# A change to a kernel

A Trainium2 kernel in raw Bass. Each change is traced through the code before it is run; then its result is given, and at the end why.

## The inputs

From the reference program:

~~~python
D_MODEL = 1024
BATCH = 1
SEQ = 512
DEPTH = 2
CHUNK = 64
HEAD_DIM = 64
ATT_HEADS = 6
ATT_WIDTH = ATT_HEADS * HEAD_DIM
ATT_LEFT_CHUNKS = 8
ATT_BAND = (ATT_LEFT_CHUNKS + 1) * CHUNK
REL_CLIP = 128
CONV_WIDTH = D_MODEL // 4
CONV_KERNEL = 31
RET_HEADS = 6
RET_WIDTH = RET_HEADS * HEAD_DIM
D_MIX = ATT_WIDTH + CONV_WIDTH + RET_WIDTH
D_IN = 3 * ATT_WIDTH + 2 * CONV_WIDTH + 4 * RET_WIDTH
SPLITS = (ATT_WIDTH, 2 * ATT_WIDTH, 3 * ATT_WIDTH,
          3 * ATT_WIDTH + 2 * CONV_WIDTH,
          3 * ATT_WIDTH + 2 * CONV_WIDTH + RET_WIDTH,
          3 * ATT_WIDTH + 2 * CONV_WIDTH + 2 * RET_WIDTH,
          3 * ATT_WIDTH + 2 * CONV_WIDTH + 3 * RET_WIDTH)
D_FF = 4 * D_MODEL
ROPE_BASE = 10000.0
EPS = 1e-6
NEG_INF = -1e30
DEPTH_2 = 1
N_HEADS = 8
V_DIM = 2 * HEAD_DIM
ROPE_THETA = 10000.0
Q_BLOCK = 128
SSM_GROUP = 16
SSM_GROUPS = 32
SSM_WIDTH = SSM_GROUP * SSM_GROUPS
SSM_STATE = 64
DT_MIN = 0.001
DT_MAX = 0.1
D_FF_2 = 2816
CONV_WIDTH_2 = 3
def setup_inputs(seed=0):
    out = dict(first_inputs(seed))
    for name, value in second_inputs(seed + 1).items():
        if name != "x":
            out[name + "_2"] = value
    return out
def setup_inputs(seed=0):
    import zlib
    import numpy as np
    out = dict(_drawn_inputs(seed))
    spreads = {}
    factors = {'norm_mlp_pre': 2.988,
     'norm_mlp_post': 3.139,
     'conv_ln_g': 3.327,
     'conv_ln_b': 3.584,
     'norm1_gain_2': 8.0,
     'q_norm_gain_2': 8.0,
     'k_norm_gain_2': 8.0,
     'lambda_q1_2': 8.0,
     'lambda_k1_2': 8.0,
     'lambda_q2_2': 64.0,
     'lambda_k2_2': 64.0,
     'subln_gain_2': 28.855,
     'ssm_a_re_2': 64.0,
     'ssm_a_im_2': 64.0,
     'ssm_log_dt_2': 64.0,
     'ssm_b_re_2': 64.0,
     'ssm_b_im_2': 64.0,
     'ssm_c_re_2': 64.0,
     'ssm_c_im_2': 64.0,
     'b_glu_2': 36.384,
     'norm2_gain_2': 7.668,
     'conv_b_2': 7.76}
    for name, (base, spread) in spreads.items():
        noise = np.random.default_rng([zlib.crc32(name.encode()), seed]).standard_normal(out[name].shape)
        drawn = base * np.exp(spread * noise) if base else spread * noise
        out[name] = __import__('jax').numpy.asarray(drawn.astype(out[name].dtype))
    for name, factor in factors.items():
        out[name] = (out[name] * factor).astype(out[name].dtype)
    return out
~~~

## The kernel

This version passes the check below. Parts that the changes do not touch are left out, as marked.

~~~python
import itertools
from contextlib import ExitStack
import numpy as np
import concourse.bass as bass
from concourse import mybir
ALU = mybir.AluOpType
ACT = mybir.ActivationFunctionType
AX_X = mybir.AxisListType.X
F32 = mybir.dt.float32
F32R = mybir.dt.float32r
P = 128
T = 512
NT = T // P
D = 1024
KD = D // P
EPS = 1e-6
DEPTH = 2
HD = 64
# ... lines 19 to 26 left out
UNIT = 2048
# ... lines 28 to 32 left out
N_UP2 = D_FF_2 // G2
# ... lines 34 to 47 left out
for _name, _w in (("g0", KD), ("g2", KD), ("qg", 1), ("kg", 1), ("subln", 1), ("a_re", NS), ("a_im", NS),
                  ("log_dt", NS), ("d", 4), ("b_glu", 4), ("conv", N_UP2 * 16)):
# ... lines 50 to 52 left out
IN_GROUPS = [("cu", 3 * W3, 2 * CW, 4), ("aq", 0, W3, 3), ("ak", W3, W3, 3), ("av", 2 * W3, W3, 0),
# ... lines 54 to 69 left out
U_SECOND = 2 * (1 + 4 + 2 + 2 + 2 + 2 + 2) + 1 + 2 + 3 * N_UP2
# ... lines 71 to 104 left out
def apart(eng, sem, value, seen):
    eng.wait_ge(sem, value)
    eng.sem_inc(seen, 1)
# ... lines 108 to 124 left out
    passes(eng, c, (n - 3) // 2, per, body)
    body((n - 3) // 2)
    down(n - 1, 0)
def mlp_steps(eng, c, step, last):
    passes(eng, c, N_UP - 2, PER_STEP, step)
    last()
def half_slot(w, n):
    return w[n // 2][:, n % 2 * SW * 2:(n % 2 + 1) * SW * 2].rearrange("p (k n) -> p k n", k=2)
def quarter(raw, n):
    return raw[:].rearrange("p (k n) -> p k n", k=2)[:, :, n * SW:(n + 1) * SW]
def build(nc, a, out):
    with ExitStack() as ctx:
        m = memory(nc)
        m.bank = [ctx.enter_context(nc.psum_tensor(f"bank{i}", [P, T], F32)) for i in range(4)]
        m.quad = ctx.enter_context(nc.psum_tensor("bank4", [P, 4, T], F32))
        m.bank += [m.quad[:, i, :] for i in range(4)]
        m.x_park = nc.dram_tensor("x_park", (P, NT * D), F32, kind="Internal").ap()
        m.bias_table = nc.dram_tensor("bias_table", (DEPTH, 6, P * N_BIAS), F32, kind="Internal").ap()
        s = {name: ctx.enter_context(nc.semaphore(name)) for name in SEMAPHORES}
        block = ctx.enter_context(nc.Block())
        @block.sync
        def _(sp):
            loads(sp, a, m, s, out)
        @block.gpsimd
        def _(pool):
            low_parts(pool, m, s)
        @block.tensor
        def _(pe):
            products(pe, m, s)
        @block.scalar
        def _(act):
            functions(act, a, m, s)
        @block.vector
        def _(dve):
            arithmetic(dve, m, s)
SEMAPHORES = [
    "x_loaded0", "x_loaded1", "x_loaded2", "x_loaded3", "x_loaded4", "x_loaded5", "x_loaded6", "x_loaded7",
    "stored",
    "const_loaded", "tmul_loaded", "cmat_loaded",
    "f_clear",
    "d_loaded0", "d_loaded1", "hid_ready", "h_sum", "t_made", "q_lo", "p_hi",
    "table_made",
    "layer_loaded",
    "rope_loaded", "decay_loaded",
    "eps_loaded",
    "bias_loaded",
    "table_loaded",
    "x_parked", "x_back",
    "taps_clear", "u_ready", "spread", "kernel_made", "glu_done",
    "arena_free",
    "w_loaded0", "w_loaded1",
    "w_hi",
    "split_ready",
    "slot_seen", "scores_seen",
    "half_done",
    "squares_made", "squares_added", "rstd",
    "post_squared", "post_summed", "post_rooted", "diag_made",
    "act_hi", "act_lo",
    "x_new", "f_done",
    "x_kept",
    "lo_piece",
    "eps_row",
    "gate_sig", "in_ready", "in_scaled",
    "conv_step",
    "act_step", "dve_step",
    "table_scaled",
    "rotated", "swapped0", "swapped1",
    "probs", "probs_scaled",
    "rough_root",
    "centred", "squared", "normed", "silu",
    "h_hi", "h_lo",
    "param_act", "param_dve",
    "trig_ready",
    "craw_loaded", "ctab_made",
    "turned",
    "pool_step",
    "skip_added",
    "gate_ready",
    "probs_turned", "att_turned",
    "state_ready",
# ... lines 205 to 211 stand in the diff
    "result_ready",
] + [f"full{i}" for i in range(8)] + [f"free{i}" for i in range(8)]
class Memory:
    pass
def memory(nc):
    top = [nc.sbuf_base]
    def put(name, shape, dt=F32, at=None):
        size = 4 * int(np.prod(shape[1:]))
        if at is None:
            at = (top[0] + 63) // 64 * 64
            top[0] = at + size
        assert at + size <= nc.sbuf_usable_end, (name, at + size, nc.sbuf_usable_end)
        return nc.alloc_sbuf_tensor_at(name, shape, dt, offset=at)
    m = Memory()
    m.act_hi = put("act_hi", [P, KD, T], F32R)
    m.act_lo = put("act_lo", [P, KD, T], F32R)
    m.w_hi = [put(f"w_hi{i}", [P, UNIT], F32R) for i in range(2)]
    m.w_lo = [put(f"w_lo{i}", [P, UNIT], F32R) for i in range(2)]
    arena = (top[0] + 63) // 64 * 64
    top[0] = arena + ARENA_KB * 1024
    m.x = put("x", [P, KD, T])
    x_at = top[0] - 4 * NT * D
    m.raw = [put(f"raw{i}", [P, UNIT]) for i in range(2)]
    m.cmat = put("cmat", [P, 5, P])
    m.ident, m.avg256, m.blk64, m.avg128, m.rot = (m.cmat[:, i, :] for i in range(5))
    m.rope = put("rope", [P, 2, T])
    m.cos, m.sin = m.rope[:, 0, :], m.rope[:, 1, :]
    m.lcol = put("lcol", [P, N_LC])
    m.q_scale = put("q_scale", [P, 2, 8, NT], at=top[0] - 4 * N_LC)
    m.scol = put("scol", [P, N_SC])
    m.kcol = put("kcol", [P, 3])
    m.eps, m.half_pi, m.per_d = (m.kcol[:, i:i + 1] for i in range(3))
    m.small = put("small", [P, 56])
    m.tmul = put("tmul", [P, TURN_A + TURN_B])
    m.std, m.rstd_post, m.rstd = m.small[:, 0:4], m.small[:, 4:8], m.small[:, 8:12]
    m.nmax, m.rowsum, m.rcp = m.small[:, 12:16], m.small[:, 16:20], m.small[:, 20:24]
    m.lam = m.small[:, 24:32]
    m.eps_col = m.small[:, 32:36]
    m.half_sums, m.post_sum, m.post_std = m.small[:, 40:48], m.small[:, 48:52], m.small[:, 52:56]
    m.par = put("par", [P, N_PAR, NS])
    m.rrow = put("rrow", [P, T])
    m.sin_t, m.cos_t = (put(f"turn_table{i}", [P, NS, TURN_A + TURN_B]) for i in range(2))
    top[0] = (top[0] + 63) // 64 * 64
    m.gate = put("gate", [P, 4, T])
    late_at = top[0]
    top[0] += 4 * 4 * T
    assert top[0] <= nc.sbuf_usable_end, top[0]
    def ar(name, shape, kb, dt=F32):
        assert kb * 1024 + 4 * int(np.prod(shape[1:])) <= ARENA_KB * 1024, name
        return put(name, shape, dt, at=arena + int(kb * 1024))
    m.squares = [ar(f"squares{i}", [P, T], 4 + 2 * i) for i in range(4)]
    m.sums = ar("sums", [P, T], 12)
    m.diag = ar("diag", [P, NT, P], 30)
    m.unused = ar("unused", [P, T], 28)
    m.f = ar("f", [P, KD, T], 40)
    m.qT = ar("qT", [P, B3, T], 0)
    m.kT = ar("kT", [P, B3, T], 6)
    m.v = ar("v", [P, NT, W3], 12)
    m.rqT = ar("rqT", [P, B3, T], 18)
    m.rkT = ar("rkT", [P, B3, T], 24)
    m.rv = ar("rv", [P, NT, W3], 30)
    m.gT = ar("gT", [P, B3, T], 36)
    m.decay = ar("decay", [P, 6, T], 42)
    m.btab = ar("btab", [P, 6, T], 54)
    m.ypad = ar("ypad", [P, CB, TAPS - 1 + T], 66)
    m.conv = ar("conv", [P, CB, T], 70.5)
    m.sig = ar("sig", [P, 2, T], 74.5)
    m.pr = ar("pr", [P, 4, T], 78.5)
    m.pt = ar("pt", [P, 3, T], 86.5)
    m.h_hi = [ar(f"h_hi{i}", [P, 4, T], 16 * i, F32R) for i in range(2)]
    m.h_lo = [ar(f"h_lo{i}", [P, 4, T], 8 + 16 * i, F32R) for i in range(2)]
    m.q_hi = ar("q_hi", [P, 7, 2, T // 2], 0, F32R)
    m.q_lo = ar("q_lo", [P, 7, 2, T // 2], 14, F32R)
    m.w_sum = [ar(f"w_sum{i}", [P, 2, SW], 58 + 4 * i) for i in range(4)]
    m.l_hi = [ar(f"l_hi{i}", [P, T], 58 + 4 * i, F32R) for i in range(4)]
    m.l_lo = [ar(f"l_lo{i}", [P, T], 60 + 4 * i, F32R) for i in range(4)]
    m.act2 = ar("act2", [P, 4, T], 74)
    m.h_sum = ar("h_sum", [P, 2, T // 2], 82)
    m.both_first = ar("both_first", [P, T], 56)
    m.hid = ar("hid", [P, 4, T], 72)
    m.hid2 = ar("hid2", [P, 2, T], 80)
    m.q2 = ar("q2", [P, KD, T], 0)
    m.k2 = ar("k2", [P, KD, T], 16)
    m.a_hi = ar("a_hi", [P, KD, T], 16, F32R)
    m.a_lo = ar("a_lo", [P, KD, T], 0, F32R)
    m.lam4 = ar("lam4", [P, 4, HD], 64)
# ... lines 298 to 315 left out
    m.partner = [ar(f"partner{i}", [P, T], 68 + 2 * i) for i in range(2)]
# ... lines 317 to 331 left out
def loads(sp, a, m, s, out):
# ... lines 333 to 338 left out
    def load(*parts, loaded="w_loaded"):
# ... lines 340 to 342 left out
        for to, of in parts:
            sp.dma_start(to(m.raw[slot]), of).then_inc(s[f"{loaded}{slot}"], 16)
        if beside:
            beside.pop(0)()
    def into(k, width, lo=0, n=None):
        return lambda r: r[:, 0:k * width].rearrange("p (k n) -> p k n", k=k)[:, :, lo:lo + (n or width)]
# ... lines 349 to 353 left out
    def layer(l):
# ... lines 355 to 362 left out
        for g, (_, c0, n, _) in enumerate(IN_GROUPS):
# ... lines 364 to 390 left out
    for to, of in ((m.b_pow[:, 0], a["bmat"]), (m.braw[:], a["braw"]), (m.rope[:], a["rope2"]),
                   (m.lam4[:].rearrange("p r d -> p (r d)"), a["lam4"].to_broadcast([P, 4 * HD]))):
        sp.dma_start(to, of).then_inc(s["table_loaded"], 16)
# ... lines 394 to 408 left out
    def up(g, _):
        for r in range(0, D, KU * P):
            load(*[(into(KU, GROUP, i * G2, G2), rows(a["w_up_2"], 0, r, KU, g * G2 + i * D_FF_2, G2)) for i in range(2)])
    def down(g, _):
        load(*[(into(2, D, i * GROUP, GROUP), rows(a["w_down_2"], 0, g * G2, 2, i * GROUP, GROUP)) for i in range(2)])
    mlp_order(sp, c, up, down, N_UP2, PER_PASS_2)
# ... lines 415 to 418 left out
def low_parts(pool, m, s):
    c = Counts()
    unit = [0]
    pool.sem_inc(s["split_ready"], 2)
# ... lines 423 to 440 left out
    def factor_lo(n, of):
        pool.wait_ge(s["w_hi"], c.up("w_hi"))
        pool.tensor_tensor(half_slot(m.w_lo, n), of, half_slot(m.w_hi, n).bitcast(F32), ALU.subtract).then_inc(s["q_lo"], 1)
        c.up("q_lo")
    def raw_free():
        pool.wait_ge(s["q_lo"], c.at("q_lo"))
        pool.sem_inc(s["split_ready"], 1)
    def mlp_step(beside=(), last=False):
# ... lines 449 to 462 left out
        lo()
        next(iter(beside), None)
    def lo(n=UNIT):
        slot = unit[0] % 2
        unit[0] += 1
        pool.wait_ge(s["w_hi"], c.up("w_hi"))
        pool.tensor_tensor(m.w_lo[slot][:, 0:n], m.raw[slot][:, 0:n], m.w_hi[slot][:, 0:n].bitcast(F32),
                           ALU.subtract).then_inc(s["split_ready"], 1)
    def pair(_):
        lo()
        lo()
# ... lines 474 to 486 left out
    def pre_norm(beside=()):
        lo()
# ... lines 489 to 501 left out
    def output_tables():
# ... lines 503 to 508 left out
        link(pool.tensor_tensor(c_re, re, wide(C_RE), ALU.mult))
        link(pool.tensor_tensor(t, im, wide(C_IM), ALU.mult))
        yield
        link(pool.tensor_tensor(c_re, c_re, t, ALU.subtract))
        link(pool.tensor_tensor(c_mi, im, wide(C_RE), ALU.mult))
        yield
        link(pool.tensor_tensor(t, re, wide(C_IM), ALU.mult))
        link(pool.tensor_tensor(c_mi, c_mi, t, ALU.add))
        yield
        link(pool.tensor_tensor(c_mi, m.zero[:].rearrange("p (n o) -> p n o", o=1).to_broadcast([P, NS, 32]), c_mi, ALU.subtract))
        for j in range(SUB):
            to_re, to_mi = (m.ctab[i][:, j + 1] if j < SUB - 1 else m.ctab_end[i][:] for i in range(2))
            yield
            link(pool.tensor_tensor(to_re, c_re, wide(POW_RE + j), ALU.mult))
            link(pool.tensor_tensor(t, c_mi, wide(POW_IM + j), ALU.mult))
            yield
            link(pool.tensor_tensor(to_re, to_re, t, ALU.add))
            link(pool.tensor_tensor(to_mi, c_mi, wide(POW_RE + j), ALU.mult))
            yield
            link(pool.tensor_tensor(t, c_re, wide(POW_IM + j), ALU.mult))
            link(pool.tensor_tensor(to_mi, to_mi, t, ALU.subtract))
        pool.sem_inc(s["ctab_made"], 1)
    def turns(b):
        shape = [P, 4, TURN_A, TURN_B]
        wide = lambda x: x[:].rearrange("p (s a b) -> p s a b", s=4, a=TURN_A)
        sin, cos, both = wide(m.sin_n[b]), wide(m.cos_n[b]), wide(m.both if b else m.both_first)
        of = slice(4 * b, 4 * b + 4)
        (sa, sb), (ca, cb) = ((x[:, of, 0:TURN_A].rearrange("p s (a o) -> p s a o", o=1).to_broadcast(shape),
                               x[:, of, TURN_A:].rearrange("p s (o b) -> p s o b", o=1).to_broadcast(shape)) for x in (m.sin_t, m.cos_t))
        if b == 0:
            pool.wait_ge(s["trig_ready"], 2)
        if b == 3:
            pool.wait_ge(s["x_parked"], 16)
        pool.tensor_tensor(sin, sa, cb, ALU.mult)
        link(pool.tensor_tensor(both, ca, sb, ALU.mult))
        yield
        link(pool.tensor_tensor(sin, sin, both, ALU.add))
        pool.tensor_tensor(cos, ca, cb, ALU.mult)
        yield
        link(pool.tensor_tensor(both, sa, sb, ALU.mult))
        link(pool.tensor_tensor(cos, cos, both, ALU.subtract))
        pool.sem_inc(s["turned"], 1)
    def whole(steps):
        for _ in steps:
            pass
    def layer(l):
        widths = [KU * n for _, _, n, _ in IN_GROUPS for _ in range(2)]
        for i, n in enumerate(widths[3:]):
            lo(n)
            if i == 2:
                scale_rows(m.qT[:])
            if i == 4:
                scale_rows(m.kT[:])
        lo()
        scale_rows(m.gT[:])
        tables = itertools.chain(output_tables(), turns(0)) if l == DEPTH - 1 else iter(())
        for steps in (0, 2, 2, 4):
            lo()
            for _ in range(steps):
                next(tables, None)
        pre_norm(tables)
        lo_quarters(4)
        lo()
        next(tables, None)
        if l < DEPTH - 1:
            mlp_steps(pool, c, lambda g: mlp_step(), lambda: mlp_step(last=True))
        else:
            for g in range(N_UP - 1):
                mlp_step(tables, g == N_UP - 2)
            whole(tables)
        lo_pieces()
        pre_norm()
        lo()
    lo_pieces()
    add_squares(1, 2)
    lo()
    add_squares(3, 4, 5, 6)
    lo()
    for l in range(DEPTH):
        layer(l)
# ... lines 589 to 603 stand in the diff
    add_squares(1, 2, 3)
    lo()
    add_squares(4, 5, 6)
    lo()
    left = 3 * N_UP2 - 3
    for _ in range(left % 2):
        lo()
    passes(pool, c, left // 2, PER_PAIR, pair)
def products(pe, m, s):
    c = Counts()
    bank = m.bank
    unit = [0]
    between = []
    for i in range(8):
        pe.sem_inc(s[f"free{i}"], 1)
    c.up("split_ready", 2)
    def fill(b):
        pe.wait_ge(s[f"free{b}"], c.up(f"free{b}"))
    def emptied(*banks):
        for b in banks:
            pe.wait_ge(s[f"free{b}"], c.at(f"free{b}") + 1)
    def next_unit():
        pe.wait_ge(s["split_ready"], c.up("split_ready"))
        unit[0] += 1
        return (unit[0] - 1) % 2
    def accumulate(b, o, pairs, first, last, end):
        steps = [(k, i) for k in pairs for i in range(3)]
        if first:
            fill(b)
        for n, ((lh, ll, rh, rl), i) in enumerate(steps):
            mm = pe.matmul(o, ll if i == 2 else lh, rl if i == 1 else rh,
                           start=first and n == 0, stop=last and n == len(steps) - 1)
        if last:
            mm.then_inc(s[f"full{b}"], 1)
        elif end:
            mm.then_inc(s["half_done"], 1)
        if between:
            between.pop(0)()
    def weights(slot, ku, n):
        return tuple(w[slot][:, 0:ku * n].rearrange("p (k n) -> p k n", k=ku) for w in (m.w_hi, m.w_lo))
    def parts_ready():
        pe.wait_ge(s["act_lo"], c.up("act_lo", KU))
    def feature_major(nb, units=2, n=GROUP, first_bank=0, ah=m.act_hi, al=m.act_lo, ku=KU, parts=1, first=None, ready=None, skip=0, to=None):
        to = to or range(first_bank, first_bank + nb)
        for u in range(skip, units):
            if ready:
                ready()
            uh, ul = first if first and u == 0 else (ah, al)
            wh, wl = weights(next_unit(), ku, n * parts)
            for part in range(parts):
                for b in range(nb):
                    cols = slice(part * n + b * P, part * n + (b + 1) * P)
                    accumulate(to[b], bank[to[b]][:],
                               [(wh[:, k, cols], wl[:, k, cols], uh[:, u * ku + k, :], ul[:, u * ku + k, :]) for k in range(ku)],
                               u == 0, u == units - 1, b == nb - 1)
    def token_major(n, to=(0, 1, 2, 3), skip=0):
        for u in range(skip, 2):
            wh, wl = weights(next_unit(), KU, n)
            for t in range(NT):
                tt = slice(t * P, (t + 1) * P)
                accumulate(to[t], bank[to[t]][:, 0:n], [(m.act_hi[:, u * KU + k, tt], m.act_lo[:, u * KU + k, tt], wh[:, k, :], wl[:, k, :])
                                                for k in range(KU)], u == 0, u == 1, t == NT - 1)
    def out_piece(b, wh, wl):
        tt = slice(b * P, (b + 1) * P)
        accumulate(b, bank[b][:], [(m.act_hi[:, k, tt], m.act_lo[:, k, tt], wh[:, k, :], wl[:, k, :]) for k in range(KU)],
                   True, False, b == 3)
    def mean_columns(b):
        fill(b)
        pe.wait_ge(s["squares_added"], c.up("squares_added", KD - 2))
        pe.wait_ge(s["squares_made"], c.up("squares_made", KD))
        for t in range(NT):
            for part, x in enumerate((m.sums, m.squares[(KD - 1) % 4])):
                mm = pe.matmul(bank[b][:, t:t + 1], x[:, t * P:(t + 1) * P], m.per_d, start=(part == 0), stop=(part == 1))
        mm.then_inc(s[f"full{b}"], 1)
    def spread_rows(b, column):
        fill(b)
        pe.wait_ge(s["cmat_loaded"], 16)
        pe.wait_ge(s["rstd"], c.up("rstd"))
        for t in range(NT):
            mm = pe.matmul(bank[b][:, t * P:(t + 1) * P], column[:, t:t + 1].to_broadcast([P, P]), m.ident, start=True, stop=True)
# ... lines 684 to 700 left out
    def busy(n):
        emptied(1)
        for _ in range(n):
# ... lines 704 to 736 left out
    def head(h):
        return slice(HD * (h % 2), HD * (h % 2) + HD)
    def retention():
        for i in range(RETENTION_STEPS):
            if LAG <= i < PAIR_STEPS + LAG:
# ... lines 742 to 746 left out
                for comp in range(2):
                    h = 2 * p + comp
                    mm = pe.matmul(bank[b][head(h), j * P:T], m.rv[:, j, h * HD:(h + 1) * HD], m.pr[:, 2 * (i % 2) + comp, 0:T - j * P],
# ... lines 750 to 763 left out
    def attention(i):
# ... lines 765 to 774 left out
        if valued(i) is not None:
# ... lines 776 to 780 left out
            for kc in range(t + 1):
                for comp in range(2):
                    h = 2 * p + comp
                    mm = pe.matmul(bank[7][head(h), t * P:(t + 1) * P], m.v[:, kc, h * HD:(h + 1) * HD],
# ... lines 785 to 843 left out
    def last_down():
        def tile(i, u, k):
            t, half = divmod(i, 2)
            cols, tt = slice(half * SW, (half + 1) * SW), slice(t * P, (t + 1) * P)
# ... lines 848 to 870 left out
    def layer(l):
# ... lines 872 to 884 left out
        between.extend([lambda g=g, steps=steps: slot(g, steps) for g, _, _, steps, _ in attention_slots()])
        for name, _, n, nb in IN_GROUPS:
# ... lines 887 to 906 left out
    for _ in range(BUSY[2]):
# ... lines 908 to 976 left out
    def k_mean(j):
# ... lines 978 to 982 left out
        pe.matmul(bank[7][:], m.e_mean[0:HD, :], m.e_parts[0:HD, :], start=False, stop=True).then_inc(s["full7"], 1)
    def hook(p):
# ... lines 985 to 991 left out
        for n in jobs_at(p, ROWS_AT):
            q_rows(n)
        for n in jobs_at(p, COLUMNS_AT):
            q_columns(n)
        for j in jobs_at(p, K_AT):
# ... lines 997 to 1015 left out
    def gate_piece(n):
        blk, half = gate_part(n)
# ... lines 1018 to 1021 left out
        accumulate(blk % 2, bank[blk % 2][:], [(wh[:, k, cols], wl[:, k, cols], m.act_hi[:, k, :], m.act_lo[:, k, :])
                                               for k in range(half * KU, (half + 1) * KU)], half == 0, half == 1, False)
# ... lines 1024 to 1027 left out
    pe.wait_ge(s["q_ready"], c.up("q_ready", 2 * KD))
    n_steps = N_HEADS * NT
    for i in range(n_steps + 4):
        if i < n_steps:
            h, t = divmod(i, NT)
            for comp in range(2):
                half = slice(HD * comp, HD * comp + HD)
                one(4 + comp, m.q2[half, h, t * P:(t + 1) * P], m.k2[half, h, 0:(t + 1) * P], bank[4 + comp][:, 0:(t + 1) * P])
# ... lines 1036 to 1070 left out
    mlp_order(pe, c, up, down, N_UP2, PER_PASS_2)
# ... lines 1072 to 1077 left out
TURN_BANKS, O_MEAN = (6, 3), (2,) * (N_HEADS - 1) + (5,)
ATT_STEPS = N_HEADS * NT + 9
GATE_STEPS = [*range(28), 29, 31, 33, 34]
def gate_part(n):
    unit, part = divmod(n, 4)
    within, half = divmod(part, 2) if n < 28 else (part % 2, part // 2)
    return 2 * unit + within, half
# ... lines 1085 to 1094 left out
def attention_slots():
    slots, p = [], 0
    for g, (_, _, _, nb) in list(enumerate(IN_GROUPS))[4:]:
# ... lines 1098 to 1142 left out
PARTNER_AT = (6, 7, 10, 11, 14, 15, 18, 19, 21, 23, 24, 26, 29, 34, 36, 40)
ROTATE_AT = (8, 9, 12, 13, 16, 17, 20, 21)
def jobs_at(p, at):
    return [n for n, q in enumerate(at) if q == p]
# ... lines 1147 to 1158 left out
def state_step(p):
    return [(block, steps.index(p)) for block, steps in enumerate(STATES_AT) if p in steps]
def functions(act, a, m, s):
# ... lines 1162 to 1184 left out
    def hi(done=None, n=UNIT, dmas=1):
# ... lines 1186 to 1188 left out
        if done == "half":
# ... lines 1190 to 1219 left out
    def post_root(lo, hi):
        act.wait_ge(s["post_summed"], c.up("post_summed"))
        act.activation(m.post_std[:, lo:hi], m.post_sum[:, lo:hi], ACT.Sqrt, scale=1.0 / D, bias=m.eps).then_inc(s["post_rooted"], 1)
# ... lines 1223 to 1236 left out
    def block(k, of, gain):
        copy_hi(m.act_hi[:, k, :], of, scale=gain(k))
    def keep(k):
# ... lines 1240 to 1243 left out
        act.sem_inc(s[f"free{b}"], 1)
        square(k, m.x[:, k, :])
    def pre_norm(gain, next_unit):
        for k in range(KD):
            act.wait_ge(s["x_new"], c.up("x_new"))
            block(k, bank[NEW_POST[k % 4]][:], gain)
# ... lines 1250 to 1257 left out
    def first_norm(gain):
# ... lines 1259 to 1280 left out
        hi("half")
# ... lines 1282 to 1287 left out
    def copy_hi(to, of, name="act_hi", **kw):
        act.activation(to, of, ACT.Copy, **kw).then_inc(s[name], 1)
        c.up(name)
    def empty(name, b):
# ... lines 1292 to 1296 left out
        else:
            evac(to, {"aq": m.qT, "ak": m.kT, "rq": m.rqT, "rk": m.rkT, "rg": m.gT}[name][:, b, :], scale=-1.0 if name == "aq" else 1.0)
            if name in ("aq", "ak", "rg") and b == B3 - 1:
                freed(to)
                act.sem_inc(s["in_ready"], 1)
# ... lines 1302 to 1321 left out
    def attention(i):
        if attended(i) is not None:
            evac(7, m.qT[:, attended(i), :])
        if turned(i):
# ... lines 1326 to 1329 left out
            act.sem_inc(s["free6"], 1)
# ... lines 1331 to 1372 left out
    def swap_halves(n):
        x, half = (m.rqT[:, n, :] if n < B3 else m.rkT[:, n - B3, :]), HD // 2
        if n >= 2:
            act.wait_ge(s["rotated"], c.at("rotated") + n - 1)
        for r in range(0, P, half):
            of = r + half if r % HD == 0 else r - half
            act.dma_start(m.sig[r:r + half, n % 2, :], x[of:of + half, :]).then_inc(s[f"swapped{n % 2}"], 16)
        if n == 2 * B3 - 1:
            c.up("rotated", 2 * B3)
    def layer(l):
        widths = [KU * n for _, _, n, _ in IN_GROUPS] + [UNIT]
# ... lines 1384 to 1389 left out
        hi("half", widths[2])
        for g in range(1, 4):
            if g > 1:
                hi(None, widths[g])
                hi("half", widths[g + 1])
            name, _, _, nb = IN_GROUPS[g]
# ... lines 1396 to 1398 left out
        for g, b, done, steps, turn in attention_slots():
            if b == 0:
                hi("half" if done else None, widths[g + 1 if done else g])
# ... lines 1402 to 1410 left out
        for g in range(D // GROUP):
            if g:
                hi()
            hi("half")
# ... lines 1415 to 1430 left out
        def clear(half):
            act.activation(m.f[:, 4 * half:4 * half + 4, :].rearrange("p k t -> p (k t)"),
# ... lines 1433 to 1444 left out
        def factor_hi(n, of, made="w_hi"):
            act.activation(half_slot(m.w_hi, n), of, ACT.Copy).then_inc(s[made], 1)
        def h_part(p, of):
            act.activation(m.q_hi[:, p], of, ACT.Copy).then_inc(s["h_hi"], 1)
        def step(last=False):
# ... lines 1450 to 1453 left out
            for p, of in ((3, m.h_sum[:]), (4, x(0, 1)), (2, x(0, 0)), (5, x(1, 0))):
                act.wait_ge(s["h_sum"], c.up("h_sum"))
                h_part(p, of)
# ... lines 1457 to 1461 left out
            factor_hi(1, quarter(m.raw[1], 0), "p_hi")
            use(0, 1, 2, 3)
            act.wait_ge(s["full3"], c.at("full3"))
            act.wait_ge(s["t_made"], c.up("t_made", 4))
            factor_hi(2, m.w_sum[0][:])
            factor_hi(3, m.w_sum[1][:])
            for b in range(4):
                squares(b)
            used = {b: c.at(f"full{b}") for b in (5, 7)}
            done = lambda b, n: act.wait_ge(s[f"full{b}"], used[b] + n)
            done(5, 1)
            factor_hi(0, m.w_sum[2][:])
            done(7, 1)
            factor_hi(1, quarter(m.raw[1], 1))
            done(5, 2)
            factor_hi(2, m.w_sum[3][:])
            c.up("q_lo", 7)
            c.up("h_hi", 7)
            if last:
                act.wait_ge(s["hid_ready"], c.at("hid_ready") + 4)
                for b in range(2):
                    last_part(b)
            name = "d_loaded" if last else "w_loaded"
            act.wait_ge(s[f"{name}0"], c.up(f"{name}0", 16))
            done(5, 3)
            half_hi(0, 0)
            if last:
                last_part(2)
            done(7, 3)
            half_hi(0, 1)
            if last:
                last_part(3)
            act.wait_ge(s[f"{name}1"], c.up(f"{name}1", 16))
            done(5, 4)
            act.activation(m.w_hi[1][:], m.raw[1][:], ACT.Copy).then_inc(s["w_hi"], 1)
            use(4, 5, 6, 7, 4, 5, 6, 7, 4, 5, 6, 7, 4, 5)
        def last_part(b):
            act.wait_ge(s["q_lo"], c.at("q_lo") - (4, 3, 2, 0)[b])
            act.activation(m.l_hi[b][:], m.act2[:, b, :], ACT.Copy).then_inc(s["h_hi"], 1)
        use(0, 1, 2, 3)
        act.wait_ge(s["full3"], c.at("full3"))
        hi()
        for b in range(4):
            squares(b)
        clear(1)
        mlp_steps(act, c, lambda g: step(), lambda: step(last=True))
        c.up("hid_ready", 4)
        c.up("h_hi", 4)
        use(0, 1, 2, 3, 4, 5, 6, 7)
        hi("half")
        for i in range(8):
            act.wait_ge(s["f_done"], c.up("f_done"))
            post_square(i, m.f[:, 4 * (i % 2) + i // 2, :], 4 * (i % 2) + i // 2)
            if i == 4:
                post_root(0, 2)
        post_root(2, 4)
        pre_norm(gain("g_next"), lambda: hi("half"))
    act.wait_ge(s["eps_loaded"], 16)
    act.wait_ge(s["const_loaded"], 16)
    rates()
    first_norm(gain("g0", m.scol, SC))
    layers(act, c, layer)
    use(0, 1, 2, 4, 5)
    full(3)
    hi()
    full(7)
    act.activation(m.e_mean[0:HD, :], m.avg128[0:HD, :], ACT.Copy, scale=2.0 / HD)
    act.activation(m.e_parts[0:HD, :], bank[7][0:HD, :], ACT.Copy).then_inc(s["eps_row"], 1)
    act.preload_act_table_set(LN_EXP)
    def block_of(j):
        return (m.q2 if j < KD else m.k2)[:, j % KD, :]
    def block_out(b, j):
        full(b)
        if j >= KD + 4:
            act.wait_ge(s["q_normed"], j - KD - 3)
        elif j >= 4:
            act.wait_ge(s["q_columns"], j // 4)
        if j == KD - 1:
            act.wait_ge(s["turned"], 4)
        act.activation(m.q_square[j % 4][:], bank[b][:], ACT.Square).then_inc(s["q_squared"], 1)
# ... lines 1542 to 1554 stand in the diff
        link(act.activation(root, m.q_mean[:], ACT.Ln))
        link(act.activation(root, root, ACT.Exp, scale=-0.5))
        act.activation(power, root, ACT.Square).then_inc(s["rough_root"], 1)
    def jobs(p):
        for n in jobs_at(p, ROWS_AT):
            evac(7, m.q_rows[:])
        for j in jobs_at(p, K_AT):
            if j >= 2:
                act.wait_ge(s["q_ready"], KD + j - 1)
# ... lines 1564 to 1571 stand in the diff
            column_root()
    def short_response():
        act.wait_ge(s["taps_clear"], 1)
        full(6)
        for q in range(4):
            strip = slice(32 * q, 32 * q + 32)
            ins = act.activation(m.taps[strip, :, :, strip].rearrange("p d b c -> p b d c"),
                                 bank[6][strip, :].rearrange("p (b d c) -> p b d c", b=4, d=SUB), ACT.Copy)
            ins.then_inc(s["kernel_made"], 1)
        act.wait_ge(s["kernel_made"], 4)
        act.sem_inc(s["free6"], 1)
    for p in range(32):
        if p and p % 4 == 0:
            hi("half" if p // 4 % 2 else None)
        if p == 2:
            act.wait_ge(s["lam_ready"], 1)
            act.activation(m.lam[:, 2:4], m.lam[:, 0:2], ACT.Exp).then_inc(s["lam_exp"], 1)
        if p % 8 >= 4:
            b = p % 4
            g = p // 8
            block_out(b, 4 * g + b)
        if p == SHORT_AT:
            short_response()
        if p in SUMS_IN_AT:
            use(*QUAD)
        if p in SUMS_OUT_AT:
            use(6)
        jobs(p)
    def v2_out(g, t):
        evac(V2_BANKS[g][t], m.v2[:, t, g * GROUP:(g + 1) * GROUP], scale=m.rstd[:, t:t + 1])
    hi()
    for p in range(V2_AT[0], PROJ_AT + 9):
        if p in SUMS_OUT_AT:
            use(6)
        if p == GELU_AT:
            for q in range(4):
                act.wait_ge(s["skip_added"], q + 1)
                link(act.activation(m.uT[:, q, :], m.uT[:, q, :], ACT.Gelu_apprx_tanh), "gelu")
            for b in range(4):
                copy_hi(in_chunks(m.u_hi[:, b, :]), in_time(m.uT[:, b, :]), "h_hi")
            act.preload_act_table_set(LN_EXP)
        for g in range(2):
            if 5 <= p - V2_AT[g] < 9:
                v2_out(g, p - V2_AT[g] - 5)
            if p == V2_AT[g] + 4:
                hi("half")
            if p == V2_AT[g] + 8:
                hi()
        if p == GLU_AT + 4:
            for b, of in enumerate(GLU_BANKS):
                evac(of, m.gate[:, b, :], ACT.Sigmoid, bias=m.scol[:, SC["b_glu"] + b:SC["b_glu"] + b + 1])
            act.preload_act_table_set(LN_EXP)
            hi()
            for b in range(4):
                act.wait_ge(s["glu_ready"], c.up("glu_ready"))
                copy_hi(in_chunks(m.g_hi[:, b, :]), in_time(m.uT[:, b, :]), "h_hi")
        if p > PROJ_AT:
            at = p - PROJ_AT - 1
            evac(PROJ_BANKS[at % 4], m.ssm[:, at, :])
            if at == 3:
                hi()
        jobs(p)
    act.wait_ge(s["q_ready"], 2 * KD)
    def gate_sigmoid(g):
        freed(0)
        freed(1)
        for b in range(4):
            gate = m.gates[:, 4 * g + b, :] if g < 2 else m.gate[:, b, :]
            act.activation(gate, gate, ACT.Sigmoid).then_inc(s["gate_ready"], 1)
    n_steps = N_HEADS * NT
    for i in range(ATT_STEPS):
        for blk in gates_done(i):
            use(blk % 2)
        if i == n_steps + 3:
            hi(1)
        if i < n_steps:
            if i % 4 == 1:
                hi(1 if i > 4 else None)
            n = (i % NT + 1) * P
            for comp in range(2):
# ... lines 1652 to 1657 left out
        if 3 <= i < n_steps + 3:
            n = ((i - 3) % NT + 1) * P
            of = TURN_BANKS[i % 2]
            full(of)
            link(act.activation(m.pt2[(i - 3) % 2][:, 0:n], bank[of][:, 0:n], ACT.Copy), "probs_turned")
            act.sem_inc(s[f"free{of}"], 1)
# ... lines 1664 to 1666 left out
        if 4 <= i < n_steps + 4 and (i - 4) % NT == NT - 1:
# ... lines 1668 to 1672 left out
            act.activation(m.q2[:, h, :], bank[7][:], ACT.Copy).then_inc(s["free7"], 1)
        if meant(i) is not None:
            inverse_root(O_MEAN[meant(i)], m.o_root[:], m.o_square[:])
        if halved(i) is not None:
            h = halved(i)
            act.wait_ge(s["o_normed"], h + 1)
            copy_hi(m.a_hi[:, h, :], m.q2[:, h, :])
# ... lines 1680 to 1682 left out
    for g in range(2):
        if g:
            hi(3)
        hi("half")
# ... lines 1687 to 1694 left out
    hi("half")
    use(0, 1, 2, 3)
    hi(3)
    hi("half", dmas=2)
    use(4, 5, 6, 7)
    for k in range(KD):
        act.wait_ge(s["x_new"], c.up("x_new"))
        block(k, bank[k][:], gain("g2", m.scol, SC))
# ... lines 1703 to 1707 left out
    hi("half", dmas=2)
# ... lines 1709 to 1711 left out
    def up(g, i):
        if not isinstance(g, int) or g:
            hi("half", dmas=2)
# ... lines 1715 to 1732 left out
    def down(g, i):
        use(4, 5, 6, 7)
        use(4, 5, 6, 7)
        if not isinstance(g, int) or g < N_UP2 - 2:
            hi(7, dmas=2)
    mlp_order(act, c, up, down, N_UP2, PER_PASS_2)
def arithmetic(dve, m, s):
# ... lines 1740 to 1764 left out
    def split(k, of, gain):
        wait("act_hi")
        dve.scalar_tensor_tensor(m.act_lo[:, k, :], of, gain(k), m.act_hi[:, k, :].bitcast(F32), ALU.mult, ALU.subtract
                                 ).then_inc(s["act_lo"], 1)
        c.up("act_lo")
    def post_diag(lo, hi, squared):
        n = hi - lo
        wait("post_squared", squared)
        dve.tensor_tensor(m.post_sum[:, lo:hi], m.half_sums[:, lo:hi], m.half_sums[:, NT + lo:NT + hi], ALU.add).then_inc(s["post_summed"], 1)
        wait("post_rooted")
        link(dve.reciprocal(m.rstd_post[:, lo:hi], m.post_std[:, lo:hi]))
        dve.wait_ge(s["cmat_loaded"], 16)
        dve.tensor_tensor(m.diag[:, lo:hi, :], m.ident.rearrange("p (o n) -> p o n", o=1).to_broadcast([P, n, P]),
                          m.rstd_post[:, lo:hi].rearrange("p (t o) -> p t o", o=1).to_broadcast([P, n, P]), ALU.mult
# ... lines 1779 to 1840 left out
    def centre(t):
        full(t)
        sums, rstd = m.small[:, 24:24 + 6], m.rstd[:, t:t + 1]
        heads = bank[t][:, 0:W3].rearrange("p (h e) -> p h e", e=HD)
        link(dve.tensor_reduce(sums, heads, AX_X, ALU.add))
        link(dve.tensor_scalar(sums, sums, rstd, -1.0 / HD, ALU.mult, ALU.mult))
        dve.scalar_tensor_tensor(m.rv[:, t, :].rearrange("p (h e) -> p h e", e=HD), heads, rstd,
                                 sums.rearrange("p (h e) -> p h e", e=1).to_broadcast([P, 6, HD]), ALU.mult, ALU.add).then_inc(s[f"free{t}"], 1)
# ... lines 1849 to 1878 left out
    def low(to, of, hi_part, ready, name):
        wait(ready)
        dve.tensor_tensor(to, of, hi_part.bitcast(F32), ALU.subtract).then_inc(s[name], 1)
# ... lines 1882 to 1938 left out
    def turn_angles():
# ... lines 1940 to 1944 left out
        whole, rest, rounded = (x[:] for x in m.turn)
        step(dve.tensor_tensor(whole, per_state(PH), times, ALU.mult))
        step(dve.tensor_scalar(rounded, whole, ROUND, None, ALU.add))
        step(dve.scalar_tensor_tensor(whole, rounded, ROUND, whole, ALU.subtract, ALU.subtract))
        step(dve.tensor_tensor(rest, per_state(PL), times, ALU.mult))
        step(dve.tensor_tensor(rest, rest, whole, ALU.subtract))
# ... lines 1951 to 1985 left out
    def layer(l):
# ... lines 1987 to 1999 left out
        for name, _, _, _ in IN_GROUPS[1:4]:
# ... lines 2001 to 2003 left out
        link(dve.memset(m.btab[0:HD, :, T - HD:T], MASKED), "table_scaled")
# ... lines 2005 to 2031 left out
        def h_low(p, of):
            low(m.q_lo[:, p], of, m.q_hi[:, p], "h_hi", "h_lo")
        def h_factors():
# ... lines 2035 to 2043 left out
            for p, of in ((3, m.h_sum[:]), (4, x(0, 1)), (2, x(0, 0)), (5, x(1, 0)), (6, x(1, 1))):
                h_low(p, of)
# ... lines 2046 to 2082 left out
        for i in range(8):
# ... lines 2084 to 2088 left out
            dve.sem_inc(s["f_done"], 1)
# ... lines 2090 to 2093 left out
        dve.sem_inc(s["arena_free"], 1)
# ... lines 2095 to 2102 left out
    dve.sem_inc(s["arena_free"], 1)
# ... lines 2104 to 2107 left out
    for b in range(4):
# ... lines 2109 to 2112 left out
        dve.sem_inc(s["u_ready"], 1)
    use(7)
    lo_rows = slice(HD // 2, HD)
# ... lines 2116 to 2118 left out
    dve.sem_inc(s["eps_row"], 1)
    dve.wait_ge(s["table_loaded"], 4 * 16)
    link(dve.tensor_scalar(m.lam[:, 6:7], m.scol[:, SC["qg"]:SC["qg"] + 1], -1.0, None, ALU.mult))
    for i in range(2):
        ins = dve.tensor_tensor_reduce(m.lam4[:, 2 * i, :], m.lam4[:, 2 * i, :], m.lam4[:, 2 * i + 1, :], 1.0, 0.0,
                                       ALU.mult, ALU.add, m.lam[:, i:i + 1])
        if i:
            ins.then_inc(s["lam_ready"], 1)
# ... lines 2127 to 2141 left out
    dve.sem_inc(s["free4"], 1)
    dve.sem_inc(s["free5"], 1)
# ... lines 2144 to 2147 left out
    def states(blk, stage):
        w0, w1, w2, w3 = (x[:] for x in m.w)
        sin, cos = m.sin_n[blk][:], m.cos_n[blk][:]
        if stage == 0:
# ... lines 2152 to 2161 left out
            for b in QUAD:
                dve.sem_inc(s[f"free{b}"], 1)
# ... lines 2164 to 2182 left out
    def skip(q):
# ... lines 2184 to 2187 left out
        dve.sem_inc(s["skip_added"], 1)
    def q_columns(n):
# ... lines 2190 to 2194 left out
        dve.sem_inc(s["q_columns"], 1)
# ... lines 2196 to 2202 left out
    def rotate(j):
        x, partner = (m.q2 if j < KD else m.k2)[:, j % KD, :], m.partner[j % 2][:]
        wait(f"partner{j % 2}", 4 * 16)
        dve.tensor_tensor(partner, partner, m.sin, ALU.mult).then_inc(s["dve_step"], 1)
        c.up("dve_step")
        link(dve.tensor_tensor(x, x, m.cos, ALU.mult))
        link(dve.tensor_tensor(x, x, partner, ALU.add), "q_ready" if j < KD else "dve_step")
    def k_block(j):
        root, x = m.q_root[j % 2][:], m.k2[:, j, :]
        use(7)
        refine(7, root, m.q_square[j % 4][:], eps=0.0)
        dve.sem_inc(s["q_normed"], 1)
        rotate(KD + j)
        link(dve.scalar_tensor_tensor(x, x, -0.5, root, ALU.mult, ALU.mult), "q_ready")
    def jobs(p):
        for j in jobs_at(p, ROTATE_AT):
# ... lines 2219 to 2221 left out
        for j in jobs_at(p, K_AT):
            k_block(j)
    for p in range(32):
# ... lines 2225 to 2230 left out
        for n in jobs_at(p, COLUMNS_OUT_AT):
            use(7)
            q_columns(n)
        for block, stage in state_step(p):
            states(block, stage)
        jobs(p)
    for p in range(V2_AT[0], PROJ_AT + 8):
# ... lines 2238 to 2245 left out
        if p == GLU_AT + 4:
            for b, of in enumerate(GLU_BANKS):
                use(of)
                freed(of)
# ... lines 2250 to 2254 left out
            dve.sem_inc(s["glu_done"], 1)
# ... lines 2256 to 2259 left out
    dve.wait_ge(s["lam_exp"], 1)
# ... lines 2261 to 2267 left out
    for i in range(ATT_STEPS):
# ... lines 2269 to 2296 left out
        if normed(i) is not None:
# ... lines 2298 to 2300 left out
            link(dve.scalar_tensor_tensor(m.q2[:, h, :], m.q2[:, h, :], m.lam[:, 5:6], m.o_root[:], ALU.mult, ALU.mult), "o_normed")
        if halved(i) is not None:
            h = halved(i)
            low(m.a_lo[:, h, :], m.q2[:, h, :], m.a_hi[:, h, :], "act_hi", "act_lo")
# ... lines 2305 to 2326 left out
    def split_bank(k):
# ... lines 2328 to 2330 left out
        dve.sem_inc(s[f"free{k}"], 1)
# ... lines 2332 to 2349 left out
        before = not isinstance(g, int) or g
# ... lines 2351 to 2371 left out
    def down(g, i):
        if isinstance(g, int) and g == N_UP2 - 1:
            for k in range(KD):
                add_to_x(4 + k % 4, k)
                dve.sem_inc(s["result_ready"], 1)
    mlp_order(dve, c, up, down, N_UP2, PER_PASS_2)
def constants():
# ... lines 2379 to 2381 left out
    for i in range(P):
        if i % HD < HD // 2:
            rot[i + HD // 2, i] = -1.0
        else:
            rot[i - HD // 2, i] = 1.0
    blk = np.kron(np.eye(P // HD), np.full((HD, HD), 1.0 / HD))
    cmat = np.stack([eye, np.full((P, P), 1.0 / CW), blk, np.full((P, P), 1.0 / P), rot], 1).astype(f)
    pos = np.arange(T, dtype=f)
    half = HD // 2
    def table(inv):
        ang = (pos[None, :] * inv.astype(f)[:, None]).astype(f).astype(np.float64)
        full = np.tile(ang, (P // half, 1))
        return np.stack([np.cos(full), np.sin(full)], 1).astype(f)
    rope1 = table((f(1.0) / (f(10000.0) ** np.linspace(0.0, 1.0, half, dtype=f))))
    rope1[np.arange(P) % HD < half, 1] *= f(-1.0)
    rope2 = table((f(1.0) / (f(10000.0) ** (np.arange(0, HD, 2, dtype=f) / f(HD)))))
    rope2[np.arange(P) % HD < half, 1] *= f(-1.0)
    log_g = np.log1p(-(2.0 ** (-5.0 - np.arange(6))))
    diff = np.arange(T)[None, :] - np.arange(P)[:, None]
    decay = np.where(diff[:, None, :] >= 0, np.exp(np.maximum(diff, 0)[:, None, :] * log_g[None, :, None]), 0.0) * HD ** -0.5
# ... lines 2402 to 2405 left out
def layout(i):
# ... lines 2407 to 2422 left out
    conv = conv.reshape(4, 2, N_UP2, 2, P)
    conv = conv.transpose(4, 2, 1, 3, 0).reshape(P, N_UP2 * 16)
    out["scol"] = np.concatenate([cols(g["norm_mix_pre"][0], KD), cols(g["norm2_gain_2"][0], KD),
                                  np.tile(g["q_norm_gain_2"][0], 2)[:, None], np.tile(g["k_norm_gain_2"][0], 2)[:, None],
                                  g["subln_gain_2"][0][:, None], states(g["ssm_a_re_2"][0]), states(g["ssm_a_im_2"][0]),
                                  states(np.repeat(g["ssm_log_dt_2"][0][:, None], HD, 1)), cols(g["ssm_d_2"].reshape(-1), 4),
                                  cols(g["b_glu_2"][0], 4), conv], 1)
    bmat = np.zeros((4, 32, 2, 4, 2, HD), np.float32)
    craw = np.zeros((2, HD, 2, NS, 2, 16), np.float32)
    braw = np.zeros((2, HD, 2, NS, 2, 16), np.float32)
    for part, name in enumerate(("re", "im")):
        b = g[f"ssm_b_{name}_2"][0].reshape(4, 4, 2, HD, 16)
        cc = g[f"ssm_c_{name}_2"][0].reshape(NS, 2, 16, HD)
        for q in range(2):
            bmat[:, 16 * q:16 * q + 16, part, :, q, :] = b[:, :, q].transpose(1, 3, 0, 2)
            craw[q, :, part, :, q, :] = cc[:, q].transpose(2, 0, 1)
            braw[q, :, part, :, q, :] = g[f"ssm_b_{name}_2"][0].reshape(NS, 2, HD, 16)[:, q].transpose(1, 0, 2)
# ... lines 2440 to 2442 left out
    out["lam4"] = np.concatenate([g[f"lambda_{n}_2"] for n in ("q1", "k1", "q2", "k2")], 1)
# ... lines 2444 to 2454 left out
~~~

## The check

Each version is built for the chip and then run in the instruction-level simulator with its race detector on. The run must end, and the outputs must be finite and agree with the reference within bounds. A version can fail by a data race, a semaphore race, a deadlock, NaN or inf, wrong values, a read of memory that it has not written, or a refusal by the build. The simulator fills memory that was never written with NaN and refuses most reads of bytes that still belong to an earlier tile.

## Change 1, to the kernel above

~~~diff
--- before.py
+++ after.py
@@ -205,7 +205,7 @@
     "gelu",
     "glu_ready",
     "q_squared", "q_columns", "q_normed", "q_ready", "partner0", "partner1",
-    "lam_exp", "lam_ready",
+    "q_made", "lam_exp", "lam_ready",
     "o_squared", "o_normed",
     "up_scaled", "tap0", "silu2", "h32",
     "added",
@@ -589,15 +589,24 @@
     lo()
     pool.wait_ge(s["arena_free"], DEPTH + 1)
     pool.memset(m.taps[:], 0.0).then_inc(s["taps_clear"], 1)
+    def fetch_partner(j):
+        pool.wait_ge(s["q_made"], j + 1)
+        if j >= 2:
+            pool.wait_ge(s["q_ready"], j - 1)
+        block = (m.q2 if j < KD else m.k2)[:, j % KD, :]
+        half = HD // 2
+        for r in range(0, P, half):
+            of = r + half if r % HD == 0 else r - half
+            pool.dma_start(m.partner[j % 2][r:r + half, :], block[of:of + half, :]).then_inc(s[f"partner{j % 2}"], 16)
     whole(turns(1))
-    lo()
-    whole(turns(2))
-    lo()
-    whole(turns(3))
-    for _ in range(4):
-        lo()
-    lo()
-    left = U_SECOND - 3 * N_UP2 + 1 - 3 - 8
+    for p in range(4, 44):
+        if p % 4 == 0:
+            lo()
+        for j in jobs_at(p, PARTNER_AT):
+            fetch_partner(j)
+        if p in (7, 11):
+            whole(turns(2 if p == 7 else 3))
+    left = U_SECOND - 3 * N_UP2 + 1 - 3 - 8 - 2
     for _ in range(left % 2):
         lo()
     passes(pool, c, left // 2, PER_PAIR, pair)
@@ -1542,13 +1551,7 @@
         gain = m.lam[:, 6:7] if j < KD else m.scol[:, SC["kg"]:SC["kg"] + 1]
         act.activation(block_of(j), bank[b][:], ACT.Copy, scale=gain).then_inc(s[f"free{b}"], 1)
         freed(b)
-    def fetch_partner(j):
-        if j >= 2:
-            act.wait_ge(s["q_ready"], j - 1)
-        half = HD // 2
-        for r in range(0, P, half):
-            of = r + half if r % HD == 0 else r - half
-            act.dma_start(m.partner[j % 2][r:r + half, :], block_of(j)[of:of + half, :]).then_inc(s[f"partner{j % 2}"], 16)
+        act.sem_inc(s["q_made"], 1)
     def column_root():
         root, power = m.q_scale[:], m.q_power[:]
         act.wait_ge(s["q_columns"], 2)
@@ -1564,8 +1567,6 @@
             else:
                 act.wait_ge(s["q_columns"], 3)
             inverse_root(7, m.q_root[j % 2][:], m.q_square[j % 4][:], eps=0.0)
-        for j in jobs_at(p, PARTNER_AT):
-            fetch_partner(j)
         for n in jobs_at(p, COLUMNS_AT):
             use(7)
         if p == COLUMN_ROOT_AT:
~~~

### Trace

1. Hunks in order.
- Hunk 1 adds a semaphore `q_made` to `SEMAPHORES`.
- Hunk 2 (`low_parts`) adds a Pool `fetch_partner(j)`. It replaces a run of `lo()` and `turns` by a loop `for p in range(4, 44)`, and subtracts 2 more from `left`. It touches `partner0/1`, `q_ready`, `turned`, `w_hi`, `split_ready` and `w_lo`.
- Hunk 3 (`functions`) removes the ACT `fetch_partner` and adds `act.sem_inc(s["q_made"], 1)` at the end of `block_out`.
- Hunk 4 removes the `PARTNER_AT` loop from the ACT `jobs`.

2. `q_made`. Does the increment mean that block j has landed? It follows `.then_inc(s[f"free{b}"], 1)` and `freed(b)`. A plain sequencer increment does not itself wait for the engine. The body of `freed` is left out, but its call stands between the activation's completion increment and the new `sem_inc`; read as a wait on `free{b}`, it orders the copy before the increment. ACT makes blocks where `p % 8 >= 4`: p=4..7 gives j=0..3, p=12..15 gives j=4..7, p=20..23 gives j=8..11, p=28..31 gives j=12..15. The block order is 0 to 15, so `q_made >= j + 1` names block j and all before it. One engine increments it, so no mixture of increments can meet the wait.

3. Partner DMA on Pool. `pool.dma_start(m.partner[j % 2][r:r + half, :], block[of:of + half, :])` moves F32 to F32 without transpose, both sides in SBUF, with partitions in dim 0. It is a legal plain copy on the software path. Four copies add 64, and DVE's `wait(f"partner{j % 2}", 4 * 16)` takes 64 per block. Can blocks j and j+2 share the semaphore in flight? For j=2 the wait is `q_ready >= 1`. That is raised by the last add of `rotate(0)`, which itself followed the full 64, so the earlier set has landed. For j=15 the wait is `q_ready >= 14`. Overwriting `partner` while it is read is closed by the same line.

4. `turns` placement. Pool trips: p=4 lo; p=6 fetch(0); p=7 fetch(1), then turns(2); p=8 lo; p=10 fetch(2); p=11 fetch(3), then turns(3). `block_out` at j=KD-1=7 (ACT p=15) waits `turned >= 4`. fetch(3) needs `q_made >= 4` (ACT p=7) and `q_ready >= 2`, raised by `rotate(1)` at DVE p=9. No cycle is seen through ACT. A DVE `states(3, ...)` stage at or before p=9 would make one, but `STATES_AT` is left out, so this stays open.

5. Where do the Pool `lo()` calls pair with ACT `hi`? Each `lo` does `pool.wait_ge(s["w_hi"], c.up("w_hi"))`, one further count each time, and then raises `split_ready`. ACT runs one `hi()` after the layers, before `full(7)`. Then `if p and p % 4 == 0` in `range(32)` gives p=4,8,...,28, seven more. Next comes one `hi()` after `v2_out`, then those at `V2_AT[g] + 4` and `+ 8`.
Old Pool: the context `lo()` before `arena_free`, then 1 + 1 + 4 + 1 = 7, so 8 in all. That agrees with the `- 8` in `left`.
New Pool: the same context `lo()`, then `p % 4 == 0` over 4..43, which is p = 4, 8, 12, 16, 20, 24, 28, 32, 36, 40: ten. That makes 11.

6. Does `left` compensate? Eleven instead of eight is three more; the new line subtracts two: `U_SECOND - 3 * N_UP2 + 1 - 3 - 8 - 2`.
`U_SECOND` = 2·15 + 1 + 2 + 3·N_UP2 = 33 + 3·N_UP2.
Old left = 33 + 1 - 3 - 8 = 23; `23 % 2` gives one `lo`, then 11 `pair` trips: 23. Total 8 + 23 = 31.
New left = 21; one `lo` and 10 pairs: 21. Total 11 + 21 = 32.
The tail is unchanged: `lo()`, `lo()`, then 3·N_UP2 - 3. With the formula's `- 3` for units done in the last layer's tail, the old sum is 3 + 31 + 2 + 3·N_UP2 - 3 = 33 + 3·N_UP2, exactly `U_SECOND`. The new sum is `U_SECOND` + 1.

7. Could something supply the extra unit? The ACT hunks add or remove no `hi`, and the SP loads and PE `next_unit` calls are untouched, so `w_hi` ends at its old count. Slot parity `unit[0] % 2` still follows the unit order, so nothing goes wrong until units run short. The k-th `lo` still handles the k-th unit, whatever the loop it sits in.

8. Following it on. After the `passes` call Pool has done one `lo` more than before, so it must split the next unit before `add_squares(1, 2, 3)`. If ACT's `hi` for that unit waits, through PE, on the norm that needs these squares, Pool stalls there; the ACT lines around it are partly left out. If Pool gets past, the final `lo` in `passes(pool, c, left // 2, PER_PAIR, pair)` of the MLP waits for a `w_hi` value one above what ACT ever produces. Either way Pool's stream never ends. The body of `passes` is left out, but the extra `lo()` exists whatever its loop form, since two `lo()` calls for each `pair` body plus the odd `lo` equal `left`.

9. Could a race or bad value appear before that? The partner writes are ordered as in step 3. No write changes its bytes, only its issuer and time. The spots used by `turns(2)` and `turns(3)` are in lines left out; block 7 still waits `turned >= 4`. No printed line shows an earlier fault.

10. Weighing. The certain fault is the unit count: Pool performs one `lo()` too many, because ten loop trips replace seven while `left` falls by only two. Its wait on `w_hi` cannot be met, so a hang is forecast. The possible `states` cycle of step 4 would end in the same class.

Verdict before the run: it deadlocks (chance of passing: 4 in 100).

### Result

The version deadlocked.

~~~text
DeadlockException: Deadlock detected!
simulate(): machine quiescent with 6 timeline(s) still parked — deadlock:
  The program has branches, so an instruction said to be still to come may never run.
  Core 0: PL is stuck at I-1511 (TensorTensor, kernel.py:469): w_hi (Sem137) is 228 and must be >= 229. Everything found on this core that adds to it has run; ACT I-11588 (Activation, kernel.py:1202) is the last in program order.
  Core 0: SP is stuck at I-15021 (EventSemaphore, just after kernel.py:417): barrier_Pool_Activation_PE_DVE_SP_release (Sem97) is 0 and must be >= 1. PL I-15024 (EventSemaphore) would add 4, but comes 6 instructions after I-1511, where PL is stuck.
  Core 0: DVE is stuck at I-15019 (EventSemaphore): barrier_Pool_Activation_PE_DVE_SP_release (Sem97) is 0 and must be >= 1. PL I-15024 (EventSemaphore) would add 4, but comes 6 instructions after I-1511, where PL is stuck.
  Core 0: ACT is stuck at I-15015 (EventSemaphore, just after kernel.py:1298): barrier_Pool_Activation_PE_DVE_SP_release (Sem97) is 0 and must be >= 1. PL I-15024 (EventSemaphore) would add 4, but comes 6 instructions after I-1511, where PL is stuck.
  Core 0: PE is stuck at I-15017 (EventSemaphore, just after kernel.py:643): barrier_Pool_Activation_PE_DVE_SP_release (Sem97) is 0 and must be >= 1. PL I-15024 (EventSemaphore) would add 4, but comes 6 instructions after I-1511, where PL is stuck.
~~~

## Trying a fix

Step 6 found it: Pool (PL) waits for `w_hi` 229 while the last ACT adder leaves 228, the one `lo()` too many. The barrier waits follow from it. The count of `left` must fall by the three added calls, so `- 2` becomes `- 3`.

~~~diff
--- before.py
+++ after.py
@@ -607,5 +607,5 @@
         if p in (7, 11):
             whole(turns(2 if p == 7 else 3))
-    left = U_SECOND - 3 * N_UP2 + 1 - 3 - 8 - 2
+    left = U_SECOND - 3 * N_UP2 + 1 - 3 - 8 - 3
     for _ in range(left % 2):
         lo()
~~~

Now `left` is 20: no odd `lo()` and ten pairs, so 11 + 20 equals the old 8 + 23 and the last wait is for 228. Each pair keeps the slot parity, and the ten trips are as before. The remaining risk is a race or wrong value that the deadlock hid, in the Pool-issued partner copies or in left-out lines; the printed waits appear to order those copies. Chance of passing: 88 in 100.

The patched version passed the check.

The run confirms the count: with `left` at 20 the program ends and its values agree, though the patched version was not run on a chip. The patch cures the fault by removing the surplus `lo()`, adds no wait, and keeps the change whole, with the partner copies still issued by Pool. The risk named in the forecast, a race or wrong value hidden by the deadlock, did not show. No other printed remainder needs the same correction.

## Why change 1 failed

The deciding rule, from the code, is that Pool may wait for no more `w_hi` increments than ACT supplies, and must still split every unit that PE's `next_unit()` waits for. Before the change, `- 8` in `left` matched the eight `lo()` calls in front of it, and that match kept the counts equal. The Trainium skill's page on debugging hangs names an unsatisfiable set of semaphore waits as a cause of hangs, so a chip would hang too; this was not run on one.

The trace in hindsight. Steps 5 to 7 decided it. The message confirms the excess of one and step 8's second ending: Pool got past the squares and stuck at the end. It puts DVE and ACT at the closing barrier, which settles step 4's possible cycle through `states`; the patched version keeps that loop and passed.

Step 6's reading of the formula's `- 3` as units done in the last layer's tail rests on left-out lines, such as the body of `lo_pieces`, and its exact match with `U_SECOND` rests on it; the surplus does not. Step 2 rested on the left-out body of `freed`, and step 6's count of `pair` trips on that of `passes`, as step 8 says. The loop `for p in range(4, 44)` makes forty trips, ten of which call `lo()`; the ten trips of step 10 and of the try are those calls.

To carry over. When a change alters how many per-unit calls stand before a counted remainder, for example by moving them into a loop, count the calls and check that the remainder changes by exactly the opposite number. Each call too many waits on a semaphore count that the other engine does not supply, and each call too few leaves a unit unsplit.
